# A change to a kernel

A Trainium2 kernel in raw Bass. Each change is traced through the code before it is run; then its result is given, and at the end why.

## The inputs

From the reference program:

~~~python
D_MODEL = 1024
BATCH = 1
SEQ = 256
DEPTH = 2
HEAD_DIM = 64
ROPE_THETA = 500000.0
ROT_DIM = HEAD_DIM // 4
GRID_W = 64
EPS = 1e-6
NEG_INF = -1e30
QBLK = 128
A_HEADS = 3 * D_MODEL // (4 * HEAD_DIM)
A_WIDTH = A_HEADS * HEAD_DIM
A_PATTERNS = ((128, 1), (512, 4), (2048, 16))
B_GROUP_DIM = 64
B_GROUPS = D_MODEL // (4 * B_GROUP_DIM)
B_WIDTH = B_GROUPS * B_GROUP_DIM
B_CHUNK = 128
EVEN_IN = 3 * A_WIDTH + 2 * B_WIDTH
C_HEADS = D_MODEL // (2 * HEAD_DIM)
C_Q_RANK = D_MODEL // 4
C_KV_RANK = D_MODEL // 8
C_NOPE = HEAD_DIM
C_ROPE = HEAD_DIM // 2
C_V = HEAD_DIM
D_HEADS = D_MODEL // (2 * HEAD_DIM)
D_KV_HEADS = 2
D_GROUP = D_HEADS // D_KV_HEADS
D_THETA = 10000.0
ODD_IN = C_Q_RANK + C_KV_RANK + C_ROPE + (D_HEADS + 2 * D_KV_HEADS) * HEAD_DIM
N_EXPERTS = 16
EC_FACTOR = 2
EXPERT_FF = 512
N_Q_HEADS = 8
N_KV_HEADS = 2
GROUP = N_Q_HEADS // N_KV_HEADS
WINDOW = 128
ATTN_BLOCK = WINDOW
Q_WIDTH = N_Q_HEADS * HEAD_DIM
KV_WIDTH = N_KV_HEADS * HEAD_DIM
def setup_inputs(seed=0):
    out = dict(first_inputs(seed))
    for name, value in second_inputs(seed + 1).items():
        if name != "x":
            out[name + "_2"] = value
    return out
def setup_inputs(seed=0):
    import zlib
    import numpy as np
    out = dict(_drawn_inputs(seed))
    spreads = {}
    factors = {'even_gmlp_norm': 2.966,
     'even_b_spatial': 2.881,
     'odd_cq_norm': 8.0,
     'odd_ckv_norm': 8.0,
     'odd_dq_norm': 8.0,
     'odd_dk_norm': 8.0,
     'norm_ffn1_2': 4.677,
     'norm_mix_2': 3.495,
     'norm_ffn2_2': 5.541,
     'attn_sinks_2': 18.126,
     'conv_ln_g_2': 22.343,
     'conv_ln_b_2': 23.126,
     'gate_a_b_2': 51.319,
     'gate_x_b_2': 33.801,
     'norm_final_2': 22.141,
     'conv_b_b_2': 8.0,
     'lru_conv_b_2': 4.944,
     'rel_bias_2': 3.226}
    for name, (base, spread) in spreads.items():
        noise = np.random.default_rng([zlib.crc32(name.encode()), seed]).standard_normal(out[name].shape)
        drawn = base * np.exp(spread * noise) if base else spread * noise
        out[name] = jnp.asarray(drawn.astype(out[name].dtype))
    for name, factor in factors.items():
        out[name] = (out[name] * factor).astype(out[name].dtype)
    return out
~~~

## The kernel

This version passes the check below. Parts that the changes do not touch are left out, as marked.

~~~python
from contextlib import ExitStack
import concourse.bass as bass
import numpy as np
from concourse import mybir
F32 = mybir.dt.float32
F32R = mybir.dt.float32r
ACT = mybir.ActivationFunctionType
ALU = mybir.AluOpType
AX = mybir.AxisListType
P = 128
T = 256
NT = T // P
D = 1024
KD = D // P
SLOT = 4096
RING = 6
EPS, LN_EPS = 1e-6, 1e-5
OFF = -1e30
E, CAP = 16, 32
GRP = P // CAP
FF = 2816
FT = FF // P
UNITS = 3 * FT
UNIT = SLOT // 4
SPLIT = 4
HD = 64
A_HEADS, C_HEADS, G_HEADS, S_HEADS = 12, 8, 8, 8
# ... lines 28 to 34 left out
START, N_SLOTS = {}, 0
# ... lines 36 to 44 left out
    at, out = 0, {}
# ... lines 46 to 51 left out
SPAN = 512
def build(nc, stream, ahead, params, consts, buckets, final_rows, x_in, out):
    ctx = ExitStack()
    with ctx:
        def sb(name, shape, dt=F32):
            return ctx.enter_context(nc.sbuf_tensor(name, shape, dt))
        def sem(name):
            return ctx.enter_context(nc.semaphore(name))
# ... lines 60 to 62 left out
        xn = sb("xn", [P, NT, D])
# ... lines 64 to 71 left out
        stat = sb("stat", [P, 256])
        ones = sb("ones", [E, T])
        bank = [ctx.enter_context(nc.psum_tensor(f"bank{i}", [P, 512], F32)) for i in range(8)]
        spread = nc.dram_tensor("spread", [8, SPAN], F32)
# ... lines 76 to 81 left out
        W = work
# ... lines 83 to 94 left out
        act_hi, act_lo = part("act_hi", work_base, 3072, [2, T]), part("act_lo", work_base, 3584, [2, T])
        unit_hi, unit_lo = part("unit_hi", work_base, 5632, [SPLIT, UNIT]), part("unit_lo", work_base, 9728, [SPLIT, UNIT])
        few_hi, few_lo = part("few_hi", cat_base, 0, [2, UNIT]), part("few_lo", work_base, 12312, [2, UNIT])
# ... lines 98 to 102 left out
        x_loaded = sem("x_loaded")
        slot_in = [sem(f"slot_in{i}") for i in range(RING)]
# ... lines 105 to 112 stand in the diff
        turned = sem("turned")
        turn_out = [sem("turn_out_act"), sem("turn_out_dve")]
        turn_src = sem("turn_src")
        proj_done = [sem("proj0_done"), sem("proj1_done")]
        proj_free = [sem("proj0_free"), sem("proj1_free")]
# ... lines 118 to 143 left out
        scattered = sem("scattered")
        scatter_added = sem("scatter_added")
        turn_hi = sem("turn_hi")
        turn_lo = sem("turn_lo")
        hi_done = sem("hi_done")
        lo_done = sem("lo_done")
        unit_used = sem("unit_used")
# ... lines 151 to 174 left out
        final_in = sem("final_in")
# ... lines 176 to 188 left out
        def step(eng, ins):
            ins.then_inc(dve_step, 1)
            dve_steps[0] += 1
            eng.wait_ge(dve_step, dve_steps[0])
# ... lines 193 to 279 left out
        pcur = region(12288, (T,))
        ybuf = region(12544, (D,))
# ... lines 282 to 293 left out
        TURNS, TURN_AT = [], {}
        for name, groups in (("n0", norm_groups(0)), ("a", A_GROUPS), ("cat_a", gated_group()), ("n1", norm_groups(1)),
                             ("n2", norm_groups(2)), ("c1", C1_GROUPS), ("c2", C2_GROUPS), ("c3", C3_GROUPS),
                             ("n3", norm_groups(3)), ("n4", norm_groups(4)), ("n5", norm_groups(5)),
                             ("s1", S1_GROUPS), ("cat_s", cat_groups(2)), ("n6", norm_groups(6)),
                             ("n7", norm_groups(7)), ("n8", norm_groups(8)), ("n9", norm_groups(9))):
            TURN_AT[name] = (len(TURNS), len(TURNS) + len(groups))
            TURNS += groups
        SPLIT_TURNS = ("n0", "cat_a", "n2", "n4", "cat_s", "n6", "n7", "n9")
        TURN_DONE, totals = [], {}
        for name, (first, end) in TURN_AT.items():
# ... lines 305 to 308 left out
        def turn_pe(pe, name, lo=0, hi=None):
            first, end = TURN_AT[name]
            for g in range(first + lo, end if hi is None else first + hi):
                if g >= 4:
                    pe.wait_ge(*TURN_DONE[g - 4])
                for src, at, rows, cols in TURNS[g][0]:
                    out = bank[g % 4][0:rows, at:at + cols]
                    if name == "s1" and g == end - 1:
                        last = nc.tensor.matmul(out, src, flip, start=True, stop=True)
                    else:
                        last = nc.tensor.transpose(out, src, ident)
                last.then_inc(turned, 1)
        def turn_evac(eng, which, name):
            for g in range(*TURN_AT[name]):
# ... lines 323 to 325 left out
                for dst, (rows, at, n), gain in TURNS[g][1]:
                    src = bank[g % 4][0:rows, at:at + n]
# ... lines 328 to 335 left out
        def split_evac(eng, which, name, j):
# ... lines 337 to 341 left out
            low = cat_lo if name.startswith("cat") else norm_lo
            for kk in range(2):
                k = 2 * j + kk
                src, high = bank[g % 4][:, kk * T:(kk + 1) * T], hT_hi[:, k, :]
# ... lines 346 to 354 left out
        def turns_out(eng, name):
            first, end = TURN_AT[name]
# ... lines 357 to 362 left out
        def down_unit(f):
            return min(3 * f + 4, UNITS - 1)
        PASS = 8
        PASS_UNITS = 3 * PASS
        STAGE_UNITS = {"a_in": 24, "a_out": 8, "c_in": 12, "c_out": 8, "ffn0": UNITS, "s_out": 8, "ffn1": UNITS,
                       "ffn2": UNITS, "r_out": 8, "ffn3": UNITS}
        def slot_end(name, u):
# ... lines 370 to 375 stand in the diff
            LOW_BASE[name] = sum(low_count(i, STAGE_UNITS[i] - 1) for i in LOW_BASE)
        def raw_unit(name, u):
            return slot(START[name] + u // 4)[:, (u % 4) * UNIT:(u % 4 + 1) * UNIT]
# ... lines 379 to 392 stand in the diff
            n = START[name] + u // 4
            v.wait_ge(hi_done, UNIT_BASE[name] + u + 1 + PASS_UNITS * it)
            low = nc.vector.tensor_tensor(low_buf(name, u), raw_unit(name, u), high_buf(name, u).bitcast(F32),
                                          ALU.subtract)
            low.then_inc(slot_used[n % RING] if slot_end(name, u) else lo_done, 1)
        def high_ready(pe, name, u, it=0):
            pe.wait_ge(hi_done, UNIT_BASE[name] + u + 1 + PASS_UNITS * it)
# ... lines 400 to 405 left out
        PROJ, PROJ_AT = [], {}
        SPLIT_PROJ = {"a_in": "n0", "a_out": "cat_a", "c_in": "n2", "c_out": "cat_c", "s_out": "cat_s", "r_out": None}
        TURNED_FROM = {"cat_a": 3, "cat_c": 4, "cat_s": 2}
        def left_ready(pe, name, j):
# ... lines 410 to 414 left out
            else:
                pe.wait_ge(*TURN_DONE[TURN_AT[turns][0] + j - TURNED_FROM.get(turns, 0)])
        def plain(n, width, last=True):
# ... lines 418 to 422 left out
        def stage(name, items):
# ... lines 424 to 439 left out
        def split_stage(m):
            for name in SPLIT_PROJ:
                first, end = PROJ_AT[name]
# ... lines 443 to 448 left out
        def freed(m, t):
            return sum(1 for i in range(m + 1) if i not in UNCOUNTED and not (i in LAST_ADDS and (t == 1 or split_stage(i)[0] in TAILS)))
# ... lines 451 to 464 left out
        def split_proj_pe(pe, name, after=None):
            first, end = PROJ_AT[name]
            left_lo = norm_lo if name in ("a_in", "c_in") else cat_lo
            for m in range(first, end):
# ... lines 469 to 492 left out
                for j in range(4):
# ... lines 494 to 511 left out
                    mm.then_inc(unit_used, 1)
                    if after is not None:
                        after(m - first, j)
        def split_proj(eng, which, name, dst=None, midway=None, after=None, among=None, evac=None):
# ... lines 516 to 537 left out
        def proj_out(eng, m, t):
            if split_stage(m):
                name, c = split_stage(m)
                eng.wait_ge(unit_used, UNIT_BASE[name] + 4 * c + 4)
# ... lines 542 to 546 left out
        def proj_copy_one(eng, m, t, dst, scalar=None):
            proj_out(eng, m, t)
            src = proj_bank(m, t)[:, 0:PROJ[m][4]]
            if len(dst.shape) == 3:
                src = src.rearrange("p (h c) -> p h c", h=dst.shape[1])
            if t == 0 or scalar:
                nc.scalar.activation(dst, src, ACT.Copy).then_inc(proj_free[t], 1)
            else:
                nc.vector.tensor_copy(dst, src).then_inc(proj_free[t], 1)
        def proj_copy(eng, name, t, dst):
            first, end = PROJ_AT[name]
            for m in range(first, end):
                proj_copy_one(eng, m, t, dst(m - first))
        def projected(eng, name):
            m = PROJ_AT[name][1] - 1
            eng.wait_ge(proj_free[0], freed(m, 0))
            eng.wait_ge(proj_free[1], freed(m, 1))
        def residual_add(v, name):
            first, end = PROJ_AT[name]
            for m in range(first, end):
# ... lines 567 to 636 stand in the diff
        HEADS = {
            "a": [(qkA[h // 2][half_rows(h), :], qkA[6 + h // 2][half_rows(h), :],
# ... lines 639 to 652 left out
        def pair_stat(g, what):
            at = 20 * (g % 3) + 4 * ("top", "sums", "sink", "sink_exp", "rsum").index(what)
# ... lines 655 to 675 left out
        def weigh_pe(pe, name, i):
            g, heads = PAIR_AT[name] + i, HEADS[name][2 * i:2 * i + 2]
            ge(pe, cat_low, g - 1)
            for s in range(NT):
                for hh in range(2):
                    if s == 0:
                        pe.wait_ge(probsT_done, 2 * g + hh + 1)
                    at = hh * NT * T + s * T
                    mm = nc.tensor.matmul(bank[2 + g % 2][64 * hh:64 * hh + 64, 0:T], heads[hh][2](s),
                                          PROBS_T[name][:, g % 2, at:at + T], start=(s == 0), stop=(s == NT - 1),
                                          skip_group_check=True)
# ... lines 687 to 799 left out
        def rope(v, items, half, signal=None, at=TMP, scratch=W):
# ... lines 801 to 843 left out
                nc.vector.tensor_tensor(gate_v, gate_v, pc("gmlp").unsqueeze(1).to_broadcast([P, NT, 256]),
                                        ALU.mult).then_inc(gating_in, 1)
# ... lines 846 to 908 left out
        C_IN = PROJ_AT["c_in"][0]
# ... lines 910 to 1052 left out
        def moe_pe(pe, l, n0):
# ... lines 1054 to 1079 left out
            def group(g, first):
                seen = 4 * l + g
                later = 0 if first else 32 * (g - 1)
                for e in range(GRP):
# ... lines 1084 to 1096 left out
                    for half, n in enumerate((na, nb)):
                        w = weights(half, n).rearrange("p (k m c) -> p k m c", k=4, m=2)
                        for kk in range(4):
                            for j in range(4):
                                mm = nc.tensor.matmul(bank[4 + e % 2][32 * j:32 * j + 32, 0:256],
# ... lines 1102 to 1104 left out
                                                      skip_group_check=True)
# ... lines 1106 to 1109 left out
                    pe.wait_ge(expert_act, 4 * seen + e + 1)
                    nc.tensor.transpose(bank[6][:, 0:P], act_e[:, e % 2, :], ident).then_inc(expert_turned, 1)
                    pe.wait_ge(expert_actT, 4 * seen + e + 1)
                    w = weights(2, nd).rearrange("p (j c) -> p j c", j=4)
                    if e >= 1:
                        pe.wait_ge(y_out[0], 4 * seen + e)
                        pe.wait_ge(y_out[1], 4 * seen + e)
                    for j in range(4):
                        for i in range(4):
                            mm = nc.tensor.matmul(bank[7][32 * i:32 * i + 32, 0:256],
                                                  actT_e[:, e % 2, j * CAP:(j + 1) * CAP],
                                                  w[:, j, i * 256:(i + 1) * 256], start=(j == 0), stop=(j == 3),
                                                  skip_group_check=True)
# ... lines 1123 to 1127 left out
                if first:
                    pe.wait_ge(route_act, a + 2)
# ... lines 1130 to 1140 stand in the diff
                pe.wait_ge(scatter_added, 4 * l + g)
                gather_pe(pe, lambda t: pick_g[:, t, :])
                pe.wait_ge(hcur_out[0], 4 * l + 1 + g)
                pe.wait_ge(hcur_out[1], 4 * l + 1 + g)
                group(g, False)
        def hcur_act(act, l, q, g=0):
            act.wait_ge(gathered, 8 * l + 1 + 2 * g)
            for k in range(4):
                last = nc.scalar.activation(hcur[:, k, :], bank[0][:, k * P:(k + 1) * P], ACT.Copy,
                                            scale=gains[:, q, k:k + 1])
            last.then_inc(hcur_out[0], 1)
        def moe_act(act, l, n0):
# ... lines 1153 to 1160 left out
            def others():
                act.wait_ge(route_pe, s + 4)
                nc.scalar.activation(pcur, bank[0][:, 0:T], ACT.Copy)
                nc.scalar.activation(putT[:, 1, :], bank[0][:, T:2 * T], ACT.Copy).then_inc(route_act, 1)
            def group(g, first):
                seen = 4 * l + g
                for e in range(GRP):
                    nd = moe_slots(n0, e, first)[2]
                    act.wait_ge(expert_gu, 4 * seen + e + 1)
                    nc.scalar.activation(silu_e[:, e % 2, :], bank[4 + e % 2][:, 0:P], ACT.Silu).then_inc(expert_silu, 1)
                    if e == 0:
                        act.wait_ge(scattered, seen + 1)
                    if first and e == 2:
                        act.wait_ge(ahead_used, AHEAD * (l + 1))
                    else:
                        act.wait_ge(slot_used[nd % RING], nd // RING + 1 + (0 if first else 2 * (g - 1)))
                    for i in range(2):
                        last = nc.scalar.activation(ybuf[32 * e:32 * e + 32, i * 256:(i + 1) * 256],
                                                    bank[7][32 * i:32 * i + 32, 0:256], ACT.Copy)
                    last.then_inc(y_out[0], 1)
                    if first and e == 1:
                        others()
                    if first and e == 2 and l == 1:
                        act.dma_start(W[:, 0:D], bass.AP(tensor=final_rows.tensor, offset=0, ap=[[0, P], [1, D]]))\
                           .then_inc(final_in, 16)
# ... lines 1186 to 1189 left out
        def hcur_dve(v, l, q, g=0):
            v.wait_ge(gathered, 8 * l + 2 + 2 * g)
            for k in range(4, KD):
                last = nc.vector.tensor_scalar(hcur[:, k, :], bank[1][:, (k - 4) * P:(k - 3) * P], gains[:, q, k:k + 1],
                                               None, ALU.mult)
            last.then_inc(hcur_out[1], 1)
        def moe_dve(v, l, n0):
# ... lines 1197 to 1207 left out
            src, dst = scan_a, scan_b
            for _ in range(CAP // 8):
                step(v, nc.vector.max(top8, src))
                step(v, nc.vector.match_replace(dst, top8, src, -1.0))
                src, dst = dst, src
# ... lines 1213 to 1215 left out
            nc.vector.tensor_scalar(placed, placed, -1.0, None, ALU.add).then_inc(route_dve, 1)
# ... lines 1217 to 1225 left out
            for t in range(NT):
                last = nc.vector.tensor_tensor(pickg[:, t, :].rearrange("p (e c) -> p e c", e=E),
                                               pick[:, t, :].rearrange("p (e c) -> p e c", e=E),
                                               aff[:, t, :].unsqueeze(2).to_broadcast([P, E, CAP]), ALU.mult)
            last.then_inc(route_dve, 1)
            def others():
# ... lines 1232 to 1238 stand in the diff
                    v.wait_ge(expert_silu, 4 * seen + e + 1)
                    nc.vector.tensor_tensor(act_e[:, e % 2, :], silu_e[:, e % 2, :], bank[4 + e % 2][:, P:2 * P],
                                            ALU.mult).then_inc(expert_act, 1)
                    v.wait_ge(expert_turned, 4 * seen + e + 1)
                    nc.vector.tensor_copy(actT_e[:, e % 2, :], bank[6][:, 0:P]).then_inc(expert_actT, 1)
                    if e == 0:
                        v.wait_ge(scattered, seen + 1)
                    if first and e == 2:
                        v.wait_ge(ahead_used, AHEAD * (l + 1))
                    else:
                        v.wait_ge(slot_used[nd % RING], nd // RING + 1 + (0 if first else 2 * (g - 1)))
                    for i in range(2, 4):
                        last = nc.vector.tensor_copy(ybuf[32 * e:32 * e + 32, i * 256:(i + 1) * 256],
                                                     bank[7][32 * i:32 * i + 32, 0:256])
# ... lines 1253 to 1268 stand in the diff
            with pool.Fori(1, E // GRP) as g:
                pool.wait_ge(scattered, 4 * l + g + 1)
# ... lines 1271 to 1284 stand in the diff
                        pe.wait_ge(*TURN_DONE[turns + k // 2])
                    nc.tensor.matmul(out, high[:, k, :], hT_hi[:, k, :], start=(k == 0), stop=False)
                    nc.tensor.matmul(out, high[:, k, :], norm_lo[:, k, :], start=False, stop=False)
                low_ready(pe, name, u, it)
                for k in range(KD):
                    mm = nc.tensor.matmul(out, low[:, k, :], hT_hi[:, k, :], start=False, stop=(k == KD - 1))
                mm.then_inc(unit_used, 1)
            def gate_up(f, it=0):
                if f >= 4:
                    pe.wait_ge(ffn_act, base + f - 3 + PASS * it)
                hidden(f, gate_unit(f), 0, it)
# ... lines 1296 to 1326 stand in the diff
            gate_up(1)
            down(0)
            with pe.Fori(0, 2) as it:
# ... lines 1330 to 1336 left out
        def ffn_act_engine(act, i):
            base, name = FT * i, f"ffn{i}"
            def tile(f, it=0):
# ... lines 1340 to 1343 left out
                act.wait_ge(unit_used, UNIT_BASE[name] + up_unit(f) + 1 + PASS_UNITS * it)
# ... lines 1345 to 1356 left out
        def ffn_dve(v, i):
            base, name = FT * i, f"ffn{i}"
            def tile(f, it=0):
# ... lines 1360 to 1364 left out
                if f >= 2:
                    v.wait_ge(unit_used, UNIT_BASE[name] + down_unit(f - 2) + 1 + PASS_UNITS * it)
                up = bank[4 + f % 4][:, T:2 * T]
                nc.vector.tensor_tensor(act_f[:, f % 2, :], silu_f[:, f % 2, :], up, ALU.mult).then_inc(ffn_product, 1)
                nc.vector.tensor_tensor(act_hi[:, f % 2, :], silu_f[:, f % 2, :], up, ALU.mult).then_inc(ffn_product, 1)
# ... lines 1370 to 1376 left out
            with v.Fori(0, 2) as it:
                for f in range(2, 2 + PASS):
# ... lines 1379 to 1393 stand in the diff
        def tap_parts(c, j):
            return glu[:, c, j:j + T], conv_s[c], convw[:, c, j:j + 1]
        def s_mix_pe(pe):
            n0 = START["s_in"]
            places = [(n0, 0, P), (n0, 2 * P, 3 * P), (n0 + 1, 0, P), (n0 + 1, 2 * P, 3 * P)]
            for c, (n, av, ag) in enumerate(places):
# ... lines 1400 to 1439 left out
        def s_mix_act(act):
            n0 = START["s_in"]
# ... lines 1442 to 1462 left out
            nc.scalar.activation(vS[:, :, :].rearrange("p a b -> p (a b)"), bank[7][:, 0:T], ACT.Copy).then_inc(v_out, 1)
            turn_evac(act, 0, "s1")
            attend_act(act, "s")
            def conv_silu():
# ... lines 1467 to 1474 left out
                for j in (2, 3):
                    act.wait_ge(silu_done, j - 1)
                    nc.scalar.activation(hT_hi[:, 2 * j:2 * j + 2, :], silu_s[:, 2 * j - 4:2 * j - 2, :],
                                         ACT.Copy).then_inc(turn_hi, 1)
            split_proj(act, 0, "s_out", midway=conv_silu)
        def s_mix_dve(v):
            v.wait_ge(x_ready, 4)
# ... lines 1482 to 1501 left out
            nc.vector.scalar_tensor_tensor(spread_sb, bank[0][0:8, :], HD ** 0.5, off_mask, ALU.mult,
                                           ALU.add).then_inc(spread_ready, 1)
# ... lines 1504 to 1516 left out
            taps(112, 114)
            turn_evac(v, 1, "s1")
# ... lines 1519 to 1524 stand in the diff
            for t in range(NT):
                last = nc.vector.bn_stats(stat[:, 136 + 6 * t:142 + 6 * t], conv_bank[t][:, :])
            step(v, last)
            for t in range(NT):
                last = nc.vector.bn_aggr(stat[:, 148 + 2 * t:150 + 2 * t], stat[:, 136 + 6 * t:142 + 6 * t])
            step(v, last)
            nc.vector.tensor_scalar(stat[:, 80:84], stat[:, 148:152], LN_EPS, None, ALU.add).then_inc(power_in, 1)
            v.wait_ge(power_out, POWERS["ln"] + 1)
# ... lines 1533 to 1544 left out
        def r_mix_pe(pe):
            n0 = START["r_in"]
# ... lines 1547 to 1621 left out
        def r_mix_dve(v):
# ... lines 1623 to 1644 left out
            for g in range(4):
# ... lines 1646 to 1652 left out
                for i in range(2 * LW):
                    j, k = i // 2, 2 * g + i % 2
                    src = pad_r[:, k, j:j + T]
# ... lines 1656 to 1672 left out
            nc.vector.scalar_tensor_tensor(tnh, spare, 1.0, tnh, ALU.add, ALU.mult).then_inc(rec_dve, 1)
# ... lines 1674 to 1691 left out
            split_low(v, "r_out", 1)
# ... lines 1693 to 1695 left out
            output_low(2)
# ... lines 1697 to 1702 stand in the diff
        def _(sp):
# ... lines 1704 to 1726 left out
            def load_ahead(l):
                sp.wait_ge(x_ready, l + 1)
# ... lines 1729 to 1732 left out
            marks = [START["moe0"] + RING, START["moe1"] + RING]
            refills(RING, marks[0])
            load_ahead(0)
# ... lines 1736 to 1742 stand in the diff
        @block.scalar
        def _(act):
            def norm(p, q):
                norm_act(act, p, f"n{q}")
                if f"n{q}" not in SPLIT_TURNS:
                    turn_evac(act, 0, f"n{q}")
            norm(0, 0)
            act.wait_ge(const_in, 32)
            a_mix_act(act)
            norm(1, 1)
            moe_act(act, 0, START["moe0"])
            norm(2, 2)
# ... lines 1755 to 1762 stand in the diff
            act.dma_start(off_mask, buckets[32:40, :]).then_inc(bucket_in, 16)
            norm(6, 5)
            s_mix_act(act)
            norm(7, 6)
            ffn_act_engine(act, 1)
            norm(8, 7)
            ffn_act_engine(act, 2)
# ... lines 1770 to 1779 stand in the diff
        def _(v):
            nc.vector.memset(ones[:, :], 1.0).then_inc(scattered, 1)
            norm_dve(v, 0, 0)
            v.wait_ge(const_in, 32)
            a_mix_dve(v)
            norm_dve(v, 1, 1)
            moe_dve(v, 0, START["moe0"])
            norm_dve(v, 2, 2)
# ... lines 1788 to 1795 stand in the diff
            norm_dve(v, 7, 6)
            ffn_dve(v, 1)
            norm_dve(v, 8, 7)
            ffn_dve(v, 2)
            norm_dve(v, 9, 8)
# ... lines 1801 to 1817 stand in the diff
            norm_pe(pe, 0)
            a_mix_pe(pe)
            norm_pe(pe, 1)
            moe_pe(pe, 0, START["moe0"])
# ... lines 1822 to 1837 left out
def rope_table(pos, width, theta):
    half = width // 2
# ... lines 1840 to 1843 left out
def constant_columns():
# ... lines 1845 to 1851 left out
    count = sum(((gap % d == 0) & (np.abs(gap) // d <= w // (2 * d))).astype(np.int64)
# ... lines 1853 to 1897 left out
        w, at = s[n].reshape(P, KD, 512), 0
# ... lines 1899 to 1967 left out
~~~

## The check

Each version is built for the chip and then run in the instruction-level simulator with its race detector on. The run must end, and the outputs must be finite and agree with the reference within bounds. A version can fail by a data race, a semaphore race, a deadlock, NaN or inf, wrong values, a read of memory that it has not written, or a refusal by the build. The simulator fills memory that was never written with NaN and refuses most reads of bytes that still belong to an earlier tile. The race detector takes semaphore waits and drains, with what follows from them, as order. Queue order serves between TensorE's matmuls and transposes, except in the row-tile case below; on another engine it does not order a compute instruction's write after an earlier compute instruction's read, whatever the distance. It also counts as data races, when nothing orders them, two engines on one PSUM bank and 32-partition quadrant, reads included; two matmuls from different row tiles of one tiling mode into one bank and quadrant; and two Pool instructions in which different Q7 cores both read or both write the same 16 partitions, the cores being counted from each operand's start partition. A wait on an engine's compute instruction covers its earlier compute instructions. Most reads of SBUF or PSUM bytes last written under another tensor's name are refused, padding included.

## Change 1, to the kernel above

~~~diff
--- before.py
+++ after.py
@@ -105,8 +105,11 @@
         slot_used = [sem(f"slot_used{i}") for i in range(RING)]
         x_ready = sem("x_ready")
         x_half = sem("x_half")
+        x_part = sem("x_part")
         tail_done = sem("tail_done")
-        sq_done = sem("sq_done")
+        scatter_part = sem("scatter_part")
+        z_done = sem("z_done")
+        sq_act, sq_dve = sem("sq_act"), sem("sq_dve")
         power_in = sem("power_in")
         power_out = sem("power_out")
         xn_done = [sem("xn0_done"), sem("xn1_done")]
@@ -370,6 +373,7 @@
             return u % 4 == 3 or u == STAGE_UNITS[name] - 1
         def low_count(name, u):
             return sum(1 for i in range(u + 1) if not slot_end(name, i))
+        FOLLOWS_UNITS = ("ffn1", "ffn2", "ffn3")
         UNIT_BASE, LOW_BASE = {}, {}
         for name in STAGE_UNITS:
             UNIT_BASE[name] = sum(STAGE_UNITS[i] for i in UNIT_BASE)
@@ -379,14 +383,14 @@
         def depth(name):
             return 2 if name == "r_out" else SPLIT
         def high_buf(name, u):
-            return (few_hi if name == "r_out" else unit_hi)[:, u % depth(name), :]
+            return few_hi[:, u % 2, :] if name == "r_out" else unit_hi[:, (UNIT_BASE[name] + u) % SPLIT, :]
         def low_buf(name, u):
-            return (few_lo if name == "r_out" else unit_lo)[:, u % depth(name), :]
+            return few_lo[:, u % 2, :] if name == "r_out" else unit_lo[:, (UNIT_BASE[name] + u) % SPLIT, :]
         def split_high(act, name, u, it=0):
             n = START[name] + u // 4
             if u % 4 == 0:
                 act.wait_ge(slot_in[n % RING], 16 * (n // RING + 1) + 16 * it)
-            if u >= depth(name):
+            if u >= depth(name) or name in FOLLOWS_UNITS:
                 act.wait_ge(unit_used, UNIT_BASE[name] + u - depth(name) + 1 + PASS_UNITS * it)
             nc.scalar.activation(high_buf(name, u), raw_unit(name, u), ACT.Copy).then_inc(hi_done, 1)
         def split_low(v, name, u, it=0):
@@ -567,70 +571,160 @@
                 for t in range(NT):
                     early = m == end - 1 and t == 0 and name in TAILS
                     if early:
-                        v.wait_ge(tail_done, TAILS.index(name) + 1)
+                        v.wait_ge(tail_done, TAIL_AT[name])
                     else:
                         proj_out(v, m, t)
                     xs = x[:, t, (m - first) * 512:(m - first + 1) * 512]
                     add = nc.vector.tensor_tensor(xs, proj_bank(m, t)[:, :], xs, ALU.add)
                     if early:
-                        add.then_inc(x_half, 1)
+                        add.then_inc(x_part, 1)
                     else:
                         add.then_inc(x_ready if m == end - 1 and t == 1 else proj_free[t], 1)
         X_SOURCE = [(x_loaded, 16), (x_ready, 1), (scatter_added, 4), (x_ready, 2), (scatter_added, 8), (x_ready, 3),
                     (x_ready, 4), (x_ready, 5), (x_ready, 6), (x_ready, 7), (x_ready, 8), (x_ready, 9)]
         TAILS = ["a_out", "c_out", "ffn0", "s_out", "ffn1", "ffn2", "ffn3"]
-        X_HALF = {1: 1, 3: 2, 6: 3, 7: 4, 8: 5, 9: 6, 11: 7}
+        PARTS, TAIL_AT, count, tails = {}, {}, 0, 0
+        for p, name in ((1, "a_out"), (2, "moe0"), (3, "c_out"), (4, "moe1"), (6, "ffn0"), (7, "s_out"), (8, "ffn1"),
+                        (9, "ffn2"), (10, "r_out"), (11, "ffn3")):
+            if name.endswith("_out"):
+                first, end = PROJ_AT[name]
+                PARTS[p] = [(proj_free[0], freed(first, 0)), (proj_free[1], freed(first, 1))]
+                if name in TAILS:
+                    count, tails = count + 1, tails + 1
+                    PARTS[p].append((x_part, count))
+                    TAIL_AT[name] = tails
+                else:
+                    PARTS[p].append((proj_free[0], freed(end - 1, 0)))
+            else:
+                count += 12 if name.startswith("moe") else 3
+                PARTS[p] = [(x_part, count - 2), (x_part, count - 1), (x_part, count)]
+                if name.startswith("ffn"):
+                    TAIL_AT[name] = tails + 1
+                    tails += 3
+        PARTS[0] = [X_SOURCE[0]] * 3
         POWERS = {name: i for i, name in enumerate(
-            ["n0", "gmlp", "n1", "n2", "latents", "heads_q", "heads_k", "n3", "f0", "n4", "n5", "ln", "n6", "n7", "n8", "n9", "f1"])}
-        SS, MS, RS = 64, 66, 68
+            ["n0", "gmlp", "n1", "n2", "latents", "heads_q", "heads_k", "n3", "f0", "n5", "ln", "n6", "n7", "n8", "n9", "f1"])}
+        SS, MS, RS = 64, 68, 70
+        HALVES = [(0, slice(0, 512)), (1, slice(0, 512)), (0, slice(512, 1024)), (1, slice(512, 1024))]
+        SQUARES = [(3 * p, p) if p < 5 else (3 * p + 1, p - 1) for p in range(12)]
         STAGE_AFTER = {"n2": "c_in", "n4": "ffn0", "n6": "ffn1", "n7": "ffn2", "n9": "ffn3"}
         EARLY = 2
         def norm_act(act, p, name=None):
-            act.wait_ge(*((x_half, X_HALF[p]) if p in X_HALF else X_SOURCE[p]))
-            squares = W[:, 13824:13824 + D]
-            nc.scalar.activation(squares, x[:, 0, :], ACT.Square, accum_out=stat[:, SS:SS + 1]).then_inc(sq_done, 1)
-            if name in STAGE_AFTER:
-                act.wait_ge(*X_SOURCE[p])
+            scratch = W[:, 0:1024] if p == 10 else W[:, 13824:14848]
+            if STAGE_AFTER.get(name) in FOLLOWS_UNITS:
                 for u in range(EARLY):
                     split_high(act, STAGE_AFTER[name], u)
+            for i in range(3):
+                t, cols = HALVES[i]
+                act.wait_ge(*PARTS[p][i])
+                if i == 2:
+                    act.wait_ge(sq_act, SQUARES[p][0] + 1)
+                nc.scalar.activation(scratch[:, 512 * (i % 2):512 * (i % 2) + 512], x[:, t, cols], ACT.Square, scale=D ** -0.5,
+                                     accum_out=stat[:, SS + i:SS + i + 1]).then_inc(sq_act, 1)
+            if STAGE_AFTER.get(name) not in (None, *FOLLOWS_UNITS):
+                act.wait_ge(*X_SOURCE[p])
+                split_high(act, STAGE_AFTER[name], 0)
             if name is not None:
                 act.wait_ge(power_out, POWERS[name] + 1)
-                nc.scalar.activation(xn[:, 0, :], x[:, 0, :], ACT.Copy, scale=stat[:, RS:RS + 1]).then_inc(xn_done[0], 1)
+                xn_act(act, RS)
+                if STAGE_AFTER.get(name) not in (None, *FOLLOWS_UNITS):
+                    split_high(act, STAGE_AFTER[name], 1)
+        def xn_act(act, at, src=None):
+            for half in range(2):
+                cols = slice(512 * half, 512 * half + 512)
+                nc.scalar.activation(xn[:, 0, cols], (x[:, 0, :] if src is None else src)[:, cols], ACT.Copy,
+                                     scale=stat[:, at:at + 1]).then_inc(xn_done[0], 1)
+        def xn_dve(v, at, src=None):
+            for half in range(2):
+                cols = slice(512 * half, 512 * half + 512)
+                nc.vector.tensor_scalar(xn[:, 1, cols], (x[:, 1, :] if src is None else src)[:, cols],
+                                        stat[:, at + 1:at + 2], None, ALU.mult).then_inc(xn_done[1], 1)
         def power_pool(pool, name, src, dst, w):
             pool.wait_ge(power_in, POWERS[name] + 1)
             nc.gpsimd.tensor_tensor(stat[:, dst:dst + w], stat[:, src:src + w], cc("half")[:, 0:w],
                                     ALU.pow).then_inc(power_out, 1)
         def norm_root(v, p, name):
             v.wait_ge(*X_SOURCE[p])
-            nc.vector.tensor_tensor_reduce(xn[:, 1, :], x[:, 1, :], x[:, 1, :], 1.0, 0.0, ALU.mult, ALU.add,
-                                           stat[:, SS + 1:SS + 2]).then_inc(sq_done, 1)
-            v.wait_ge(sq_done, 2 * (p + 1))
-            nc.vector.tensor_scalar(stat[:, MS:MS + 2], stat[:, SS:SS + 2], 1.0 / D, EPS, ALU.mult,
-                                    ALU.add).then_inc(power_in, 1)
+            nc.vector.tensor_tensor_reduce(xn[:, 1, 512:1024], x[:, 1, 512:1024], x[:, 1, 512:1024], 1.0 / D, 0.0,
+                                           ALU.mult, ALU.add, stat[:, SS + 3:SS + 4]).then_inc(sq_dve, 1)
+            v.wait_ge(sq_act, SQUARES[p][0] + 3)
+            v.wait_ge(sq_dve, SQUARES[p][1] + 1)
+            nc.vector.scalar_tensor_tensor(stat[:, MS:MS + 2], stat[:, SS:SS + 2], EPS, stat[:, SS + 2:SS + 4], ALU.add,
+                                           ALU.add).then_inc(power_in, 1)
             v.wait_ge(power_out, POWERS[name] + 1)
         def norm_dve(v, p, q):
+            stage = STAGE_AFTER.get(f"n{q}")
             norm_root(v, p, f"n{q}")
-            nc.vector.tensor_scalar(xn[:, 1, :], x[:, 1, :], stat[:, RS + 1:RS + 2], None, ALU.mult).then_inc(xn_done[1], 1)
-            if f"n{q}" in STAGE_AFTER:
+            xn_dve(v, RS)
+            if stage is not None and stage not in FOLLOWS_UNITS:
                 for u in range(EARLY):
-                    split_low(v, STAGE_AFTER[f"n{q}"], u)
+                    split_low(v, stage, u)
             if f"n{q}" not in SPLIT_TURNS:
                 turn_evac(v, 1, f"n{q}")
+        def ahead_low(v, stage):
+            for u in range(EARLY):
+                split_low(v, stage, u)
+        zs = [W[:, 1024:2048], W[:, 4096:5120]]
+        ZX, ZZ, ZM, ZR = 80, 84, 88, 104
+        def double_norm_act(act):
+            scratch = [W[:, 13824:14336], W[:, 14336:14848]]
+            order = [("x", 0), ("z", 0), ("x", 1), ("z", 1), ("x", 2), ("z", 2), ("x", 3)]
+            for n, (what, i) in enumerate(order):
+                t, cols = HALVES[i]
+                if what == "x":
+                    act.wait_ge(*(PARTS[4][i] if i < 3 else X_SOURCE[4]))
+                    src, at = x[:, t, cols], ZX + i
+                else:
+                    act.wait_ge(z_done, i + 1)
+                    src, at = zs[t][:, cols], ZZ + i
+                if n >= 2:
+                    act.wait_ge(sq_act, SQUARES[4][0] + n - 1)
+                nc.scalar.activation(scratch[n % 2], src, ACT.Square, scale=D ** -0.5,
+                                     accum_out=stat[:, at:at + 1]).then_inc(sq_act, 1)
+            split_high(act, "ffn0", 0)
+            act.wait_ge(power_out, POWERS["f0"] + 1)
+            xn_act(act, ZR + 2, zs[0])
+            split_high(act, "ffn0", 1)
+        def weighted_part(v, i):
+            t, cols = HALVES[i]
+            if i == 0:
+                v.wait_ge(final_in, 16)
+            v.wait_ge(*(PARTS[4][i] if i < 3 else X_SOURCE[4]))
+            nc.vector.tensor_tensor(zs[t][:, cols], x[:, t, cols], W[:, cols], ALU.mult).then_inc(z_done, 1)
+        def double_norm_dve(v):
+            v.wait_ge(scatter_added, 8)
+            v.wait_ge(z_done, 4)
+            nc.vector.tensor_tensor_reduce(xn[:, 1, 512:1024], zs[1][:, 512:1024], zs[1][:, 512:1024], 1.0 / D, 0.0,
+                                           ALU.mult, ALU.add, stat[:, ZZ + 3:ZZ + 4]).then_inc(sq_dve, 1)
+            v.wait_ge(sq_act, SQUARES[4][0] + 7)
+            v.wait_ge(sq_dve, SQUARES[4][1] + 1)
+            nc.vector.scalar_tensor_tensor(stat[:, ZM:ZM + 2], stat[:, ZX:ZX + 2], EPS, stat[:, ZX + 2:ZX + 4], ALU.add,
+                                           ALU.add)
+            step(v, nc.vector.tensor_tensor(stat[:, ZM + 2:ZM + 4], stat[:, ZZ:ZZ + 2], stat[:, ZZ + 2:ZZ + 4], ALU.add))
+            nc.vector.scalar_tensor_tensor(stat[:, ZM + 2:ZM + 4], stat[:, ZM:ZM + 2], EPS, stat[:, ZM + 2:ZM + 4], ALU.mult,
+                                           ALU.add).then_inc(power_in, 1)
+            v.wait_ge(power_out, POWERS["f0"] + 1)
+            xn_dve(v, ZR + 2, zs[1])
+            for u in range(EARLY):
+                split_low(v, "ffn0", u)
+        def restore_pool(pool):
+            pool.wait_ge(power_out, POWERS["f0"] + 1)
+            for t in range(NT):
+                last = nc.gpsimd.tensor_scalar(x[:, t, :], zs[t], stat[:, ZR + t:ZR + t + 1], None, ALU.mult)
+            last.then_inc(x_ready, 1)
         def norm_pe(pe, q):
-            pe.wait_ge(xn_done[0], q + 1)
-            pe.wait_ge(xn_done[1], q + 1)
-            turn_pe(pe, f"n{q}")
+            for half in range(2):
+                pe.wait_ge(xn_done[0], 2 * q + half + 1)
+                pe.wait_ge(xn_done[1], 2 * q + half + 1)
+                turn_pe(pe, f"n{q}", 2 * half, 2 * half + 2)
             if f"n{q}" not in SPLIT_TURNS:
                 turns_out(pe, f"n{q}")
-        def final_norm(v, p, i):
-            norm_root(v, p, f"f{i}")
-            v.wait_ge(final_in, 16 * (i + 1))
+        def final_norm(v):
+            norm_root(v, 11, "f1")
+            v.wait_ge(final_in, 32)
             for t in range(NT):
-                last = nc.vector.scalar_tensor_tensor(x[:, t, :], x[:, t, :], stat[:, RS + t:RS + t + 1],
-                                                      W[:, 0:D], ALU.mult, ALU.mult)
-                if i == 1 and t == 0:
-                    last.then_inc(x_half, 1)
-            last.then_inc(x_ready, 1)
+                nc.vector.scalar_tensor_tensor(x[:, t, :], x[:, t, :], stat[:, RS + t:RS + t + 1], W[:, 0:D], ALU.mult,
+                                               ALU.mult).then_inc(x_ready if t else x_half, 1)
         def half_rows(h):
             return slice(64 * (h % 2), 64 * (h % 2) + 64)
         band = cc("band")
@@ -1130,11 +1224,11 @@
                     pe.wait_ge(route_dve, d + 6)
                 pe.wait_ge(y_out[0], 4 * seen + 4)
                 pe.wait_ge(y_out[1], 4 * seen + 4)
-                for t in range(NT):
-                    for half in range(2):
-                        mm = nc.tensor.matmul(bank[2 * t + half][:, :], pcur[:, t * P:(t + 1) * P],
-                                              ybuf[:, half * 512:(half + 1) * 512], start=True, stop=True)
-                mm.then_inc(scattered, 1)
+                for i in range(4):
+                    half, t = divmod(i, 2)
+                    mm = nc.tensor.matmul(bank[2 * t + half][:, :], pcur[:, t * P:(t + 1) * P],
+                                          ybuf[:, half * 512:(half + 1) * 512], start=True, stop=True)
+                    mm.then_inc(scattered if i == 3 else scatter_part, 1)
             group(0, True)
             with pe.Fori(1, E // GRP) as g:
                 pe.wait_ge(staged, 3 * l + g)
@@ -1232,7 +1326,7 @@
                 v.wait_ge(route_pe, s + 5)
                 nc.vector.tensor_copy(putT[:, 2:4, :].rearrange("p a b -> p (a b)"),
                                       bank[1][:, :]).then_inc(route_dve, 1)
-            def group(g, first):
+            def group(g, first, weighted=False):
                 seen = 4 * l + g
                 for e in range(GRP):
                     nd = moe_slots(n0, e, first)[2]
@@ -1253,16 +1347,24 @@
                     last.then_inc(y_out[1], 1)
                     if first and e == 1:
                         others()
-                v.wait_ge(scattered, seen + 2)
-                for t in range(NT):
-                    for half in range(2):
-                        xs = x[:, t, half * 512:(half + 1) * 512]
-                        last = nc.vector.tensor_tensor(xs, bank[2 * t + half][:, :], xs, ALU.add)
-                last.then_inc(scatter_added, 1)
+                for i in range(4):
+                    t, cols = HALVES[i]
+                    if i == 3:
+                        v.wait_ge(scattered, seen + 2)
+                    else:
+                        v.wait_ge(scatter_part, 12 * l + 1 + i + 3 * g)
+                    xs = x[:, t, cols]
+                    nc.vector.tensor_tensor(xs, bank[2 * t + i // 2][:, :], xs,
+                                            ALU.add).then_inc(scatter_added if i == 3 else x_part, 1)
+                    if weighted and l == 1:
+                        weighted_part(v, i)
             group(0, True)
-            with v.Fori(1, E // GRP) as g:
+            with v.Fori(1, E // GRP - l) as g:
                 hcur_dve(v, l, q, g)
                 group(g, False)
+            if l == 1:
+                hcur_dve(v, l, q, E // GRP - 1)
+                group(E // GRP - 1, False, True)
         def moe_pool(pool, l):
             pool.wait_ge(route_act, 2 * l + 2)
             pool.wait_ge(route_dve, 6 * l + 6)
@@ -1271,14 +1373,15 @@
                 for t in range(NT):
                     nc.gpsimd.tensor_copy(pick_g[:, t, :], W[:, bass.ds(g * P + 8192 + 512 * t, P)])
                 nc.gpsimd.tensor_copy(pcur, W[:, bass.ds(g * T + 10240, T)]).then_inc(staged, 1)
+        NEXT_FFN = {"ffn1": "ffn2"}
         FFN_TURNS = {"ffn0": "n4", "ffn1": "n6", "ffn2": "n7", "ffn3": "n9"}
         def ffn_pe(pe, i):
             base, name = FT * i, f"ffn{i}"
             turns = TURN_AT[FFN_TURNS[name]][0]
             def hidden(f, u, at, it):
                 out = bank[4 + f % 4][:, at:at + T]
-                high = unit_hi[:, u % SPLIT, :].rearrange("p (k c) -> p k c", k=KD)
-                low = unit_lo[:, u % SPLIT, :].rearrange("p (k c) -> p k c", k=KD)
+                high = high_buf(name, u).rearrange("p (k c) -> p k c", k=KD)
+                low = low_buf(name, u).rearrange("p (k c) -> p k c", k=KD)
                 high_ready(pe, name, u, it)
                 for k in range(KD):
                     if u == 0 and k % 2 == 0:
@@ -1296,31 +1399,30 @@
                 hidden(f, up_unit(f), T, it)
             def down(f, it=0):
                 u = down_unit(f)
+                high, low = high_buf(name, u), low_buf(name, u)
                 high_ready(pe, name, u, it)
                 pe.wait_ge(ffn_act, base + f + 1 + PASS * it)
                 if f == FT - 1:
                     low_ready(pe, name, u, it)
-                    for j in range(4):
-                        t, half = j // 2, j % 2
-                        for left, right in ((act_hi, unit_hi), (act_lo, unit_hi), (act_hi, unit_lo)):
-                            mm = nc.tensor.matmul(bank[j][:, :], left[:, f % 2, t * P:(t + 1) * P],
-                                                  right[:, u % SPLIT, half * 512:(half + 1) * 512], start=False,
-                                                  stop=(right is unit_lo), skip_group_check=True)
-                        if j == 1:
-                            mm.then_inc(tail_done, 1)
-                    mm.then_inc(unit_used, 1)
+                    for i in range(4):
+                        half, t = divmod(i, 2)
+                        for left, right in ((act_hi, high), (act_lo, high), (act_hi, low)):
+                            mm = nc.tensor.matmul(bank[2 * t + half][:, :], left[:, f % 2, t * P:(t + 1) * P],
+                                                  right[:, half * 512:(half + 1) * 512], start=False,
+                                                  stop=(right is low), skip_group_check=True)
+                        mm.then_inc(unit_used if i == 3 else tail_done, 1)
                     return
                 for j in range(4):
                     t, half = j // 2, j % 2
                     for left in (act_hi, act_lo):
                         nc.tensor.matmul(bank[j][:, :], left[:, f % 2, t * P:(t + 1) * P],
-                                         unit_hi[:, u % SPLIT, half * 512:(half + 1) * 512],
+                                         high[:, half * 512:(half + 1) * 512],
                                          start=(f == 0 and left is act_hi), stop=False, skip_group_check=True)
                 low_ready(pe, name, u, it)
                 for j in range(4):
                     t, half = j // 2, j % 2
                     mm = nc.tensor.matmul(bank[j][:, :], act_hi[:, f % 2, t * P:(t + 1) * P],
-                                          unit_lo[:, u % SPLIT, half * 512:(half + 1) * 512], start=False,
+                                          low[:, half * 512:(half + 1) * 512], start=False,
                                           stop=False, skip_group_check=True)
                 mm.then_inc(unit_used, 1)
             gate_up(0)
@@ -1379,15 +1481,19 @@
                     tile(f, it)
             for f in range(2 + 2 * PASS, FT):
                 tile(f)
-            for t in range(NT):
-                if t == 0:
-                    v.wait_ge(tail_done, TAILS.index(name) + 1)
+            if NEXT_FFN.get(name):
+                ahead_low(v, NEXT_FFN[name])
+            if name == "ffn0":
+                v.wait_ge(x_ready, 3)
+            for i in range(4):
+                t, cols = HALVES[i]
+                if i == 3:
+                    v.wait_ge(unit_used, UNIT_BASE[name] + UNITS)
                 else:
-                    v.wait_ge(unit_used, UNIT_BASE[name] + UNITS)
-                for half in range(2):
-                    xs = x[:, t, half * 512:(half + 1) * 512]
-                    last = nc.vector.scalar_tensor_tensor(xs, bank[2 * t + half][:, :], 0.5, xs, ALU.mult, ALU.add)
-                last.then_inc(x_ready if t else x_half, 1)
+                    v.wait_ge(tail_done, TAIL_AT[name] + i)
+                xs = x[:, t, cols]
+                nc.vector.scalar_tensor_tensor(xs, bank[2 * t + i // 2][:, :], 0.5, xs, ALU.mult,
+                                               ALU.add).then_inc(x_ready if i == 3 else x_part, 1)
         conv_bank = [bank[4], bank[6]]
         convw = pc("convw").rearrange("p (c j) -> p c j", c=4)
         TAPS = [(c, j) for c in range(4) for j in range(KW)]
@@ -1519,6 +1625,7 @@
             v.wait_ge(rows_in, 32)
             attend_dve(v, "s", lambda i: taps(114 + 5 * i, 119 + 5 * i) if i < 2 else None, norm_conv)
             split_proj(v, 1, "s_out", evac=conv_low)
+            ahead_low(v, "ffn1")
             residual_add(v, "s_out")
         def norm_conv(v):
             v.wait_ge(conv_turned, 1)
@@ -1697,6 +1804,7 @@
             output_low(3)
             for u in range(2, 8):
                 split_low(v, "r_out", u)
+            ahead_low(v, "ffn3")
             residual_add(v, "r_out")
         block = ctx.enter_context(nc.Block())
         @block.sync
@@ -1736,7 +1844,7 @@
             refills(marks[0], marks[1])
             load_ahead(1)
             refills(marks[1], N_SLOTS)
-            for t, (signal, value) in enumerate(((x_half, 8), (x_ready, 10))):
+            for t, (signal, value) in enumerate(((x_half, 1), (x_ready, 10))):
                 sp.wait_ge(signal, value)
                 sp.dma_start(out[t * P:(t + 1) * P, :], x[:, t, :]).then_inc(stored, 16)
             sp.wait_ge(stored, 16 * NT)
@@ -1755,8 +1863,7 @@
             c_mix_act(act)
             norm(3, 3)
             moe_act(act, 1, START["moe1"])
-            norm_act(act, 4)
-            norm(5, 4)
+            double_norm_act(act)
             ffn_act_engine(act, 0)
             act.wait_ge(*X_SOURCE[6])
             act.dma_start(onehot, buckets[0:32, :]).then_inc(bucket_in, 16)
@@ -1770,10 +1877,10 @@
             norm(9, 8)
             r_mix_act(act)
             r_gates_act(act)
-            act.wait_ge(*X_SOURCE[10])
+            norm(10, 9)
+            act.wait_ge(sq_act, SQUARES[10][0] + 3)
             act.dma_start(W[:, 0:D], bass.AP(tensor=final_rows.tensor, offset=D, ap=[[0, P], [1, D]]))\
                .then_inc(final_in, 16)
-            norm(10, 9)
             ffn_act_engine(act, 3)
             norm_act(act, 11)
         @block.vector
@@ -1788,8 +1895,7 @@
             c_mix_dve(v)
             norm_dve(v, 3, 3)
             moe_dve(v, 1, START["moe1"])
-            final_norm(v, 4, 0)
-            norm_dve(v, 5, 4)
+            double_norm_dve(v)
             ffn_dve(v, 0)
             norm_dve(v, 6, 5)
             s_mix_dve(v)
@@ -1801,17 +1907,19 @@
             r_mix_dve(v)
             norm_dve(v, 10, 9)
             ffn_dve(v, 3)
-            final_norm(v, 11, 1)
+            final_norm(v)
         @block.gpsimd
         def _(pool):
             pool.wait_ge(const_in, 32)
             for name in POWERS:
-                src, dst, w = {"gmlp": (80, 104, 8), "latents": (80, 104, 4), "heads_q": (84, 108, 16), "heads_k": (100, 124, 4), "ln": (80, 104, 4)}.get(name, (MS, RS, 2))
+                src, dst, w = {"gmlp": (80, 104, 8), "latents": (80, 104, 4), "heads_q": (84, 108, 16), "heads_k": (100, 124, 4), "ln": (80, 104, 4), "f0": (ZM, ZR, 4)}.get(name, (MS, RS, 2))
                 power_pool(pool, name, src, dst, w)
                 if name == "n1":
                     moe_pool(pool, 0)
                 if name == "n3":
                     moe_pool(pool, 1)
+                if name == "f0":
+                    restore_pool(pool)
         @block.tensor
         def _(pe):
             pe.wait_ge(const_in, 32)
~~~

### Trace

Step 1. Hunks in order.
- Semaphores: `sq_done` goes; `x_part`, `scatter_part`, `z_done`, `sq_act`, `sq_dve` come.
- `high_buf`/`low_buf`: the slot becomes `(UNIT_BASE[name] + u) % SPLIT`, while r_out keeps `few_hi`/`few_lo` with `u % 2`; `FOLLOWS_UNITS` makes `split_high` wait even at u < 4.
- Norms: squares go by halves (three on ACT, one on DVE); stat columns SS 64, MS 68, RS 70; scratch W 13824:14848, or W 0:1024 for p 10.
- `double_norm_act`, `weighted_part`, `double_norm_dve`, `restore_pool`: two norms fused, zs at W 1024:2048 and 4096:5120, stat 80..91 and 104..107.
- `norm_pe`: two waits per norm on each `xn_done`.
- MoE scatter: `scatter_part` for three pieces, `scattered` for the fourth; the last group of l = 1 is peeled out of the DVE loop.
- FFN: PE through `high_buf`; the last down goes column half first; adds signal `x_part`, then `x_ready`.
- `ahead_low` before the final adds of s_out, ffn1 and r_out.
- Output store, ACT, DVE and Pool programs follow suit; the wait on `X_SOURCE[10]` in the ACT program goes.

Step 2. Do the `sq_act` counts fit? p 0..4 start at 0, 3, 6, 9, 12. p 4 is the double norm with seven increments, ending at 19. p 5 never runs. p 6 starts at 3*6+1 = 19. `sq_dve` has one per norm: p 4 waits for 5, p 6 for `SQUARES[6][1] + 1` = 6. The counts agree.

Step 3. Do the `x_part` counts fit? a_out 1, moe0 13, c_out 14, moe1 26, ffn0 29, s_out 30, ffn1 33, ffn2 36, ffn3 39. Each MoE has four groups of three. DVE makes every increment. `scatter_part` for l = 1, g = 3, i = 0 waits 12+1+0+9 = 22; before that group come 12+9 = 21, so its first piece gives 22. These close.

Step 4. Is the double norm's arithmetic right? The first norm scales by r = (ms_x+EPS)^-0.5, giving z*r. The second then needs z / sqrt(ms_z + EPS*(ms_x+EPS)). The code forms ZM = ms_x + EPS, then `stat[:, ZM:ZM + 2], EPS, stat[:, ZM + 2:ZM + 4], ALU.mult, ALU.add`. That is the same expression. The first of the three ops has no increment, but `step` waits on the second, and a wait covers earlier ones of the engine. The value comes out right.

Step 5. Are the double norm's scratch halves ordered? Instruction n >= 2 waits for `SQUARES[4][0] + n - 1`, which is completion of instruction n-2, the last user of that half. Each z square waits `z_done` i+1. `weighted_part` waits for its own `x_part` (the fourth piece for `scatter_added` 8) before reading x, and for `final_in` 16. Pool's `restore_pool` reads zs during ffn0 and overwrites x; DVE adds to x only after `v.wait_ge(x_ready, 3)`. Pool waits on `power_out`, which follows DVE's waits for every square. Where `norm_lo`, `silu_f` and `act_f` lie is in lines left out, so an overlap with zs cannot be judged.

Step 6. Which slots does the rotation give? The bases are a_in 0, a_out 24, c_in 32, c_out 44, ffn0 52, s_out 118, ffn1 126, ffn2 192, r_out 258, ffn3 266. Fori passes advance 24 units, a multiple of 4, so the static index stays right. For ffn1 u = 0 the slot is 126 % 4 = 2, last used by unit 122; the wait is 126-4+1 = 123, exactly that unit's completion. For ffn2 u = 0 the slot is 0, last user 188, wait 189. DVE's `split_low` waits only on `hi_done`, which inherits the same `unit_used` bound through ACT. For ffn1 and ffn2 the low slots are protected as well.

Step 7. Does the same bound serve ffn3, which follows r_out? r_out does not live in `unit_lo`. The printed layout is `few_lo` at `part("few_lo", work_base, 12312, [2, UNIT])` and `unit_lo` at 9728 on the same `work_base`, with UNIT = 1024.
- `few_lo` slot 0: 12312..13335; slot 1: 13336..14359.
- `unit_lo` slot 2: 11776..12799; slot 3: 12800..13823.

ffn3 u = 0 is unit 266, slot 2; u = 1 is unit 267, slot 3. Slot 2 therefore overlaps `few_lo` slot 0 in 12312..12799, and slot 3 overlaps both `few_lo` slots. The modulo rule assumes the earlier user of the bytes is the unit four before, which is false here.

Step 8. When are those bytes written? The DVE tail of r_mix is

`for u in range(2, 8): split_low(v, "r_out", u)`, then `ahead_low(v, "ffn3")`, then `residual_add`.

r_out units 0, 2, 4, 6 use `few_lo` slot 0 and 1, 3, 5, 7 slot 1. `ahead_low` for u = 0 waits `hi_done >= 267`. ACT makes that increment in `norm_act` for p 10, where the FOLLOWS split now stands before any `PARTS` wait. It waits `unit_used >= 266 + 0 - 4 + 1` = 263, five r_out units. For u = 1 the wait is 264, six units. ACT's earlier `split_high("r_out", 7)` waited 258+7-2+1 = 264, so 264 is the most this chain gives.

Step 9. Who still reads? PE reads the low part of r_out unit 6 from `few_lo` slot 0 and signals 265 after it; unit 7 from slot 1 gives 266. Nothing printed makes DVE wait for 265 or 266 before writing `unit_lo` slots 2 and 3. The wait that would, `proj_out` with `unit_used` at `UNIT_BASE + 4*c + 4`, stands in `residual_add`, after `ahead_low`. The removed `act.wait_ge(*X_SOURCE[10])` formerly put ACT behind that addition; its substitutes come after the early split. The slot DMA waits concern the ring and give no order on PE's last two units. The tail of `r_gates_act` is left out, but it would have to wait for all of r_out to help.

Step 10. Could PE simply be ahead? The split writes follow `split_low` of unit 7 almost at once, while PE still has the matmuls of units 6 and 7. The write of unit 266's low part thus meets an unordered read of unit 264's low part, and clobbered bytes would also spoil r_out's product. The scratch for p 10 does avoid `few_lo` (it moved to W 0:1024), but `unit_lo` did not.

Step 11. Remaining places. `split_high` for ffn3 writes `unit_hi` 7680..9727, away from `few_lo`; whether r_mix scratch lies there is left out. A deadlock at the `ahead_low` calls does not appear: besides the slot DMA, ACT needs only PE units, which do not need the additions that follow. The store waits `x_half` 1, now incremented only in `final_norm`, which fits.

Step 12. The counts and the fused norm hold on the printed lines. The forecast is a data race: DVE writing `unit_lo` slots 2 and 3 for ffn3 while PE may still read `few_lo` for r_out units 6 and 7. Wrong values could follow, but the race detector should meet the unordered pair first.

Verdict before the run: it fails with a data race (chance of passing: 8 in 100).

### Result

The version failed with a data race.

~~~text
RaceCondition: Single-core race (core 0)
WRITE(unit_lo_55) without proper synchronization with prior op READ(few_lo_57) which is PE instruction #7343, but this WRITE is only synchronized with PE instructions through #7333.
Prior Instruction I-11343 :  PE Matmult out=[dt.float32@bank6_set:[[512, 128], [1, 512]]] in=[dt.float32r@few_lo_57_set:[[2048, 128], [1, 512]], dt.float32r@hT_hi_49_set+1152:[[2048, 128], [1, 128]]] start_tensor_calc=False stop_tensor_calc=False tile_size=(128, 128) tile_position=(0, 0) 
Current Instruction I-4489 : DVE TensorTensor wait:S[hi_done]>=267 out=[dt.float32r@unit_lo_55_set+2048:[[4096, 128], [1, 1024]]] in=[dt.float32@ring_set:[[24576, 128], [1, 1024]], dt.float32@unit_hi_54_set+2048:[[4096, 128], [1, 1024]]] op=AluOpType.subtract  update:S[lo_done]++1
~~~

## Trying a fix

Steps 7 to 9 found it: DVE's `hi_done` wait at 267 precedes its `unit_lo` write at +2048, slot 2, while PE #7343 still reads `few_lo` slot 0; the inherited order reaches only #7333. `ahead_low(v, "ffn3")` needs `unit_used` at 266 first, covering slot 3 too.

~~~diff
--- before.py
+++ after.py
@@ -1805,4 +1805,5 @@
             for u in range(2, 8):
                 split_low(v, "r_out", u)
+            v.wait_ge(unit_used, UNIT_BASE["ffn3"])
             ahead_low(v, "ffn3")
             residual_add(v, "r_out")
~~~

`UNIT_BASE["ffn3"]` is 266, the count that PE reaches after the last r_out matmul, so both early writes follow every `few_lo` read. PE already has all eight low parts by then and likely needs none of the later additions, so no cycle appears. The early splits still precede `residual_add`. The main risk is a fault in ffn3 or the final norm that this race hid, since neither finished in the failing run. Chance of passing: 85 in 100.

The patched version passed the check.

The pass confirms that a `unit_used` wait at 266 before `ahead_low(v, "ffn3")` removes the race, and no second fault shows; the patched version was not run on a chip. It cures the fault and keeps the early call. Slot 2 alone needs only 265; slot 3 needs 266. Given up is an overlap: the r_out additions of the first column half, and ACT's squares that wait on them, now follow the whole stage. That PE needs none of the later additions was, as the forecast's "likely" admits, a guess at left-out lines.

## Why change 1 failed

The deciding rule, from the code: the modulo wait covers PE's work only through the unit four before, which is enough where the earlier user of the bytes is in the same rotation, and r_out's low parts use another buffer, `few_lo`, at overlapping offsets.

Before the change these bytes were protected in more than one way. ffn3's first low parts went to slots 0 and 1, 9728..11775, clear of `few_lo`. They also came in `norm_dve`, behind `residual_add` and its `proj_out` wait, 258 + 4 + 4 = 266.

A chip could be harmed too: the Trainium skill's architecture overview says engines synchronise only through semaphores (not run).

The trace in hindsight. Steps 7 to 9 decided it, and they hold: the overlap of the two buffers, the waits 263 and 264, and the missing 265 and 266.

Step 9 left the tail of `r_gates_act` open as a possible order. The message settles that: PE's read was beyond what DVE was synchronised with. Step 5's doubt over `norm_lo`, `silu_f` and `act_f` rested on left-out lines; the pass of the patched version shows no fault the check finds there. Step 10's spoiled product is the same fault, gone in the patched version.

To carry over. When a write is moved earlier and relies on a rotating-slot wait, check that the earlier users of its bytes belong to that rotation; if a buffer outside it overlaps those bytes, find the order after that buffer's last access.
